# A change to a kernel

A Trainium2 kernel in Tile for eight cores. Each change is traced through the code before it is run; then its result is given, and at the end why.

## The inputs

From the reference program:

~~~python
D_MODEL = 1024
BATCH = 1
SEQ = 1024
DEPTH = 1
D_MIX = D_MODEL
ATT_HEADS = 8
ATT_HEAD_DIM = 64
ATT_WIDTH = ATT_HEADS * ATT_HEAD_DIM
DILATED_GROUPS = ((128, 1), (512, 4), (2048, 16))
ATT_BLOCK = 128
MLSTM_HEADS = 4
MLSTM_HEAD_DIM = 128
MLSTM_WIDTH = MLSTM_HEADS * MLSTM_HEAD_DIM
MLSTM_CHUNK = 64
MLSTM_CONV = 4
D_FF = 2816
FFN_CONV = 3
EPS = 1e-6
PROJ_WIDTH = 3 * ATT_WIDTH + 4 * MLSTM_WIDTH + 2 * MLSTM_HEADS
SPLITS = (ATT_WIDTH, 2 * ATT_WIDTH, 3 * ATT_WIDTH,
          3 * ATT_WIDTH + MLSTM_WIDTH, 3 * ATT_WIDTH + 2 * MLSTM_WIDTH,
          3 * ATT_WIDTH + 3 * MLSTM_WIDTH, 3 * ATT_WIDTH + 4 * MLSTM_WIDTH,
          3 * ATT_WIDTH + 4 * MLSTM_WIDTH + MLSTM_HEADS)
kernel_name = "hymba_dilated_mlstm_convffn"
_first_inputs = setup_float32
_narrow_inputs = setup_float32
~~~

The reference program's inputs, by name, type and shape, before any split over the cores:

~~~text
x: bfloat16 [1, 1024, 1024]
w_in: bfloat16 [1, 1024, 3592]
mlstm_conv_w: bfloat16 [1, 4, 1024]
mlstm_conv_b: bfloat16 [1, 1024]
mlstm_i_bias: bfloat16 [1, 4]
mlstm_f_bias: bfloat16 [1, 4]
att_out_norm_w: bfloat16 [1, 512]
mlstm_out_norm_w: bfloat16 [1, 512]
w_out: bfloat16 [1, 1024, 1024]
mixer_norm_w: bfloat16 [1, 1024]
ffn_norm_w: bfloat16 [1, 1024]
w_ffn_up: bfloat16 [1, 1024, 5632]
ffn_conv_w: bfloat16 [1, 3, 5632]
ffn_conv_b: bfloat16 [1, 5632]
w_ffn_down: bfloat16 [1, 2816, 1024]
final_norm_w: bfloat16 [1024]
~~~

## The kernel

This version passes the check below.

~~~python
import math
from contextlib import ExitStack
import ml_dtypes
import numpy as np
import concourse.bass as bass
from concourse import mybir
ACTF = mybir.ActivationFunctionType
ALU = mybir.AluOpType
AX = mybir.AxisListType
BF = mybir.dt.bfloat16
F32 = mybir.dt.float32
GROUPS = [list(range(8))]
EPS = 1e-6
NEG = -1e30
def input_shard_spec():
    return {
        "mlstm_i_bias": (None, ("core_a", "core_b")),
        "mlstm_f_bias": (None, ("core_a", "core_b")),
    }
def _bf16_round(v):
    u = np.asarray(v, np.float32).view(np.uint32)
    r = ((u + 0x7FFF + ((u >> 16) & 1)) & 0xFFFF0000).astype(np.uint32)
    return r.view(np.float32)
def _bias_table():
    best = None
    for k in range(-400, 400):
        t = float(_bf16_round(np.float32(k / 256.0)))
        e = 0.0
        for m in (2.0, 3.0):
            e = max(e, abs(float(_bf16_round(np.float32(t + math.log(m)))) - (t + math.log(m))))
        if best is None or e < best[0]:
            best = (e, t)
    t = best[1]
    return [NEG, t, t + math.log(2.0), t + math.log(3.0)]
def _consts():
    tab = np.array(_bias_table(), np.float32)
    a = np.arange(128)
    q = np.zeros((128, 1024), np.float32)
    qt = np.zeros((128, 1024), np.float32)
    for c in range(8):
        d = (7 - c) * 128 + a[:, None] - a[None, :]
        cnt = ((d >= 0) & (d <= 128)).astype(int) + ((d >= 0) & (d <= 512) & (d % 4 == 0)) + ((d >= 0) & (d % 16 == 0))
        m = tab[cnt]
        q[:, c * 128:(c + 1) * 128] = m
        qt[:, c * 128:(c + 1) * 128] = m.T
    ident = np.eye(128, dtype=np.float32)
    sel = np.zeros((8, 8, 128), np.float32)
    for i in range(8):
        sel[i, i, :] = 1.0
    tri = np.triu(np.ones((8, 8), np.float32), 1)
    b = ml_dtypes.bfloat16
    tm = np.where(a[:, None] > a[None, :], 0.0, 3e38)
    cb = np.concatenate([ident, -ident, q, qt, tm], axis=1).astype(b)
    return cb, ident, sel.reshape(8, 1024), tri
def kernel(tc, ins, outs):
    nc = tc.nc
    out = outs[0][0]
    x = ins["x"][0]
    w_in = ins["w_in"][0]
    w_out = ins["w_out"][0]
    w_up = ins["w_ffn_up"][0]
    w_dn = ins["w_ffn_down"][0]
    V_, S_, T_, G_ = nc.vector, nc.scalar, nc.tensor, nc.gpsimd
    ccb, cid, csel, ctri = _consts()
    cb_d = nc.inline_tensor(ccb, name="c_cb")
    id_d = nc.inline_tensor(cid, name="c_id")
    sel_d = nc.inline_tensor(csel, name="c_sel")
    tri_d = nc.inline_tensor(ctri, name="c_tri")
    pid = nc.partition_id()
    hid = pid // 2
    with ExitStack() as es:
        cp = es.enter_context(tc.sbuf_pool(name="cp", bufs=1))
        wk = es.enter_context(tc.sbuf_pool(name="wk", bufs=3))
        pp = es.enter_context(tc.psum_pool(name="pp", bufs=2))
        def bank(name):
            return pp.tile([128, 512], F32, name=name, tag="a", bufs=5)
        def small(shape, dt, name):
            return pp.tile(shape, dt, name=name, tag="s", bufs=3)
        def ct(shape, dt, name, tag=None):
            return cp.tile(shape, dt, name=name, tag=tag or name)
        mhalf = ct([128, 8], F32, "mhalf")
        V_.memset(mhalf[:], -0.5)
        warm = ct([128, 1], F32, "warm")
        S_.activation(warm[:], mhalf[:, 0:1], ACTF.Exp)
        X = ct([128, 8, 1024], BF, "X")
        W = ct([128, 8, 578], BF, "W")
        cbt = ct([128, 2432], BF, "cbt")
        trim = cbt[:, 2304:2432]
        idb, nidb, bq, bqt = cbt[:, 0:128], cbt[:, 128:256], cbt[:, 256:1280], cbt[:, 1280:2304]
        vec = ct([64, 128], BF, "vec")
        vec2 = ct([8, 352], BF, "vec2")
        V_.memset(vec[:], 0.0)
        sy, ac = nc.sync, nc.scalar
        def load_x(i):
            sy.dma_start(X[:, i, :], x[i * 128:(i + 1) * 128, :])
        def load_w(eng, o, n, s):
            eng.dma_start(W[:, :, o:o + n], w_in[:, bass.ds(s, n)].rearrange("(k p) c -> p k c", p=128))
        load_x(0)
        ac.dma_start(vec[0:8, :], ins["mixer_norm_w"][0].rearrange("(k p) -> k p", p=128))
        sy.dma_start(cbt[:, 0:256], cb_d[:, 0:256])
        load_x(1)
        load_w(ac, 384, 64, 1024 + pid * 64)
        load_w(ac, 448, 64, 2560 + pid * 64)
        load_x(2)
        load_w(ac, 512, 64, 3072 + pid * 64)
        load_x(3)
        load_w(sy, 576, 1, 3584 + hid)
        load_w(sy, 577, 1, 3588 + hid)
        idf = ct([128, 128], F32, "idf")
        sy.dma_start(idf[:], id_d[:])
        load_w(sy, 0, 64, pid * 64)
        load_w(sy, 64, 64, 512 + pid * 64)
        load_w(sy, 128, 128, 1536 + hid * 128)
        load_w(sy, 256, 128, 2048 + hid * 128)
        ibias = ct([128, 2], BF, "ibias")
        sy.dma_start(ibias[:, 0:1], ins["mlstm_i_bias"][0:1, 0:1].to_broadcast([128, 1]))
        sy.dma_start(ibias[:, 1:2], ins["mlstm_f_bias"][0:1, 0:1].to_broadcast([128, 1]))
        tri = ct([8, 8], F32, "tri")
        sy.dma_start(tri[:], tri_d[:])
        cw = ins["mlstm_conv_w"][0].rearrange("j (e c) -> e j c", e=2)
        sy.dma_start(vec[24:28, :], cw[0, :, bass.ds(hid * 128, 128)])
        sy.dma_start(vec[28:32, :], cw[1, :, bass.ds(hid * 128, 128)])
        sy.dma_start(vec[32:34, :], ins["mlstm_conv_b"][0].rearrange("(e c) -> e c", e=2)[:, bass.ds(hid * 128, 128)])
        sel = ct([8, 1024], F32, "sel")
        sy.dma_start(sel[:], sel_d[:])
        load_x(4)
        load_x(5)
        sy.dma_start(cbt[:, 256:1280], cb_d[:, 256:1280])
        load_x(6)
        load_x(7)
        sy.dma_start(cbt[:, 1280:], cb_d[:, 1280:])
        sy.dma_start(vec[8:16, :], ins["ffn_norm_w"][0].rearrange("(k p) -> k p", p=128))
        sy.dma_start(vec[16:24, 0:64], ins["att_out_norm_w"][0].rearrange("(k p) -> k p", p=64))
        sy.dma_start(vec[16:24, 64:128], ins["mlstm_out_norm_w"][0].rearrange("(k p) -> k p", p=64))
        sy.dma_start(vec[40:48, :], ins["final_norm_w"][:].rearrange("(k p) -> k p", p=128))
        fw = ins["ffn_conv_w"][0]
        fb = ins["ffn_conv_b"]
        for gv in range(2):
            sy.dma_start(vec2[4 * gv:4 * gv + 3, :], fw[:, bass.ds(gv * 2816 + pid * 352, 352)])
            sy.dma_start(vec2[4 * gv + 3:4 * gv + 4, :], fb[:, bass.ds(gv * 2816 + pid * 352, 352)])
        xown = ct([128, 1024], BF, "xown")
        for g in range(8):
            sy.dma_start(xown[g * 16:(g + 1) * 16, :], x[bass.ds(g * 128 + pid * 16, 16), :])
        WO = ct([128, 8, 1024], BF, "WO")
        sy.dma_start(WO[0:64], w_out[0:512, :].rearrange("(r p) c -> p r c", p=64))
        sy.dma_start(WO[64:128], w_out[512:1024, :].rearrange("(r p) c -> p r c", p=64))
        WU = ct([128, 8, 704], BF, "WU")
        sy.dma_start(WU[:, :, 0:352], w_up[:, bass.ds(pid * 352, 352)].rearrange("(k p) c -> p k c", p=128))
        sy.dma_start(WU[:, :, 352:704], w_up[:, bass.ds(2816 + pid * 352, 352)].rearrange("(k p) c -> p k c", p=128))
        wdr = w_dn.rearrange("(r q) c -> r q c", q=352)
        CN = (128, 128, 96)
        onesf = ct([128, 128], F32, "onesf")
        V_.memset(onesf[:], 1.0)
        onesb = ct([128, 128], BF, "onesb")
        V_.memset(onesb[:], 1.0)
        xT = [ct([128, 8, 512], BF, f"xT{e}") for e in range(2)]
        VV = ct([128, 8, 2, 65], BF, "VV")
        V_.memset(VV[:, :, :, 64:65], 1.0)
        thO = ct([128, 8, 64], F32, "thO")
        Z = ct([128, 2, 8], F32, "Z")
        V_.memset(Z[:], 0.0)
        qT = ct([65, 1024], BF, "qT")
        kT = ct([65, 1024], BF, "kT")
        G_.memset(kT[64:65, :], 1.0)
        G_.memset(qT[64:65, :], 0.0)
        m65 = ct([128, 8, 65], BF, "m65")
        G_.memset(m65[:], 0.0)
        zero8 = ct([8, 128], F32, "zero8")
        V_.memset(zero8[:], 0.0)
        pm = ct([1, 9], F32, "pm")
        V_.memset(pm[:], 0.0)
        I32 = mybir.dt.int32
        def rsqrt(dst, v, shape):
            G_.tensor_tensor(dst, v, mhalf[0:shape[0], 0:shape[1]], ALU.pow)
        V0 = ct([128, 8], F32, "V0")
        vp = small([128, 8], BF, "vp0")
        T_.transpose(vp[:], vec[0:8, :], idb[0:8, 0:8])
        V_.tensor_copy(V0[:], vp[:])
        def fold(eng, lo, hi, ks=range(8)):
            for k in ks:
                eng.tensor_scalar(W[:, k, lo:hi], W[:, k, lo:hi], V0[:, k:k + 1], None, op0=ALU.mult)
        ssx = ct([128, 8], F32, "ssx")
        rsx = ct([128, 8], F32, "rsx")
        rsh = ct([128, 8], F32, "rsh")
        rsB = [ct([128, 512], F32, f"rsB{e}", tag="rsB") for e in range(2)]
        def x_turn(i):
            e, l = i // 4, i % 4
            tp = small([128, 8, 128], BF, "tp")
            for k in range(8):
                T_.transpose(tp[:, k, :], X[:, i, k * 128:(k + 1) * 128], idb)
            yield
            V_.tensor_copy(xT[e][:, :, l * 128:(l + 1) * 128], tp[:])
            yield
        def x_sq(i):
            sq = wk.tile([128, 1024], BF, name="sq", bufs=1)
            S_.activation(sq[:], X[:, i, :], ACTF.Square, accum_out=ssx[:, i:i + 1])
        def x_rs(i):
            c = slice(i, i + 2)
            V_.tensor_scalar(ssx[:, c], ssx[:, c], 1.0 / 1024, EPS, op0=ALU.mult, op1=ALU.add)
            rsqrt(rsx[:, c], ssx[:, c], (128, 2))
        def half_scale(c):
            V_.tensor_scalar(rsh[:, c], rsx[:, c], 0.5, None, op0=ALU.mult)
        def tok_scale(e):
            p = bank("rp")
            for l in range(4):
                dg = wk.tile([128, 128], F32, name="dg", bufs=4)
                V_.tensor_scalar(dg[:], idf[:], rsx[:, e * 4 + l:e * 4 + l + 1], None, op0=ALU.mult)
                T_.matmul(p[:, l * 128:(l + 1) * 128], onesf[:], dg[:], start=True, stop=True)
                if l % 2 == 1:
                    yield
            S_.copy(rsB[e][:], p[:])
            yield
        def tm_tile(i):
            e, l = i // 4, i % 4
            tm = small([128, 194], F32, "tm")
            for k in range(8):
                T_.matmul(tm[:], xT[e][:, k, l * 128:(l + 1) * 128], W[:, k, 384:578], start=(k == 0), stop=(k == 7))
            r = rsx[:, i:i + 1]
            V_.tensor_scalar(Z[:, :, i:i + 1], tm[:, 192:194].unsqueeze(2), r, None, op0=ALU.mult)
            V_.tensor_scalar(VV[:, i, :, 0:64], tm[:, 0:128].rearrange("p (u c) -> p u c", u=2), r, None, op0=ALU.mult)
            S_.activation(thO[:, i, :], tm[:, 128:192], ACTF.Tanh, scale=rsh[:, i:i + 1])
        def proj(p, e, lo, hi):
            for k in range(8):
                T_.matmul(p[:], W[:, k, lo:hi], xT[e][:, k, :], start=(k == 0), stop=(k == 7))
        def qk(e):
            p = bank("pq")
            proj(p, e, 0, 128)
            yield
            sl = slice(e * 512, (e + 1) * 512)
            V_.scalar_tensor_tensor(qT[0:64, sl], p[0:64, :], 0.125, rsB[e][0:64, :], op0=ALU.mult, op1=ALU.mult)
            V_.tensor_tensor(kT[0:64, sl], p[64:128, :], rsB[e][64:128, :], ALU.mult)
            yield
        DT = ct([128, 8, 1024], BF, "DT")
        em = ct([128, 8], F32, "em")
        def gates(e):
            gz = wk.tile([128, 2, 8], F32, name="gz", bufs=1)
            for u in range(2):
                V_.tensor_scalar(gz[:, u, :], Z[:, u, :], ibias[:, u:u + 1], None, op0=ALU.add)
            zf = gz[:, 1, :]
            ga = wk.tile([128, 8], F32, name="ga", bufs=1)
            V_.scalar_tensor_tensor(ga[:], zf, -1.0, zf, op0=ALU.mult, op1=ALU.min)
            S_.activation(ga[:], ga[:], ACTF.Exp)
            yield
            y0 = wk.tile([128, 8], F32, name="y0", bufs=1)
            V_.tensor_scalar(y0[:], ga[:], -0.251, 0.94, op0=ALU.mult, op1=ALU.add)
            V_.tensor_tensor(y0[:], y0[:], ga[:], ALU.mult)
            ey = wk.tile([128, 8], F32, name="ey", bufs=1)
            S_.activation(ey[:], y0[:], ACTF.Exp)
            yield
            nd = wk.tile([128, 2, 8], F32, name="nd", bufs=1)
            V_.scalar_tensor_tensor(nd[:, 0, :], ga[:], 1.0, ey[:], op0=ALU.add, op1=ALU.subtract)
            V_.scalar_tensor_tensor(nd[:, 1, :], ga[:], 1.0, ey[:], op0=ALU.add, op1=ALU.add)
            V_.reciprocal(nd[:, 1, :], nd[:, 1, :])
            V_.tensor_tensor(nd[:, 0, :], nd[:, 0, :], nd[:, 1, :], ALU.mult)
            V_.scalar_tensor_tensor(y0[:], nd[:, 0, :], 2.0, y0[:], op0=ALU.mult, op1=ALU.add)
            lf = wk.tile([128, 8], F32, name="lf", bufs=1)
            V_.scalar_tensor_tensor(lf[:], zf, 0.0, y0[:], op0=ALU.min, op1=ALU.subtract)
            yield
            g1 = small([8, 2, 128], F32, "g1")
            T_.transpose(g1[:, 0, :], lf[:], idf[:])
            T_.transpose(g1[:, 1, :], gz[:, 0, :], idf[:])
            gr = wk.tile([8, 2, 128], F32, name="gr", bufs=1)
            V_.tensor_copy(gr[:], g1[:])
            F = wk.tile([8, 128], F32, name="F", bufs=1)
            V_.tensor_tensor_scan(F[:], gr[:, 0, :], zero8[:], 0.0, ALU.add, ALU.add)
            yield
            g2 = small([8, 1], F32, "g2")
            T_.matmul(g2[:], tri[:], F[:, 127:128], start=True, stop=True)
            V_.tensor_scalar(F[:], F[:], g2[:], None, op0=ALU.add)
            A = wk.tile([8, 128], F32, name="A", bufs=1)
            V_.tensor_tensor(A[:], gr[:, 1, :], F[:], ALU.subtract)
            M = wk.tile([8, 128], F32, name="M", bufs=1)
            V_.tensor_tensor_scan(M[:], zero8[:], A[:], 0.0, ALU.add, ALU.max)
            yield
            g3 = small([1, 8], F32, "g3")
            T_.transpose(g3[:], M[:, 127:128], idf[0:8, 0:8])
            V_.tensor_tensor_scan(pm[:, 1:9], zero8[0:1, 0:8], g3[:], 0.0, ALU.add, ALU.max)
            yield
            g4 = small([8, 1], F32, "g4")
            T_.transpose(g4[:], pm[:, 0:8], idf[0:1, 0:1])
            V_.tensor_scalar(M[:], M[:], g4[:], None, op0=ALU.max)
            fm = wk.tile([8, 128], F32, name="fm", bufs=1)
            V_.tensor_tensor(fm[:], F[:], M[:], ALU.add)
            yield
            g5 = small([128, 2, 8], F32, "g5")
            T_.transpose(g5[:, 0, :], A[:], idf[0:8, 0:8])
            T_.transpose(g5[:, 1, :], fm[:], idf[0:8, 0:8])
            Ac = wk.tile([128, 8], F32, name="Ac", bufs=1)
            V_.tensor_scalar(Ac[:], g5[:, 0, :], math.log(0.25 * 128 ** -0.5), None, op0=ALU.add)
            S_.activation(em[:, e * 4:e * 4 + 4], g5[:, 1, e * 4:e * 4 + 4], ACTF.Exp, scale=-1.0)
            yield
            Mb = bank("Mb")
            for l in range(4):
                i = e * 4 + l
                T_.matmul(Mb[:, l * 128:(l + 1) * 128], sel[:, i * 128:(i + 1) * 128], M[:], start=True, stop=True)
            yield
            for j in range(e * 4 + 4):
                lo = max(j * 128, e * 512)
                S_.activation(DT[:, j, lo:(e + 1) * 512], Mb[:, lo - e * 512:], ACTF.Exp, bias=Ac[:, j:j + 1], scale=-1.0)
            yield
            for j in range(e * 4 + 4):
                if j >= e * 4:
                    d = DT[:, j, j * 128:(j + 1) * 128]
                    V_.tensor_tensor(d, d, trim, ALU.min)
            yield
        mqk = [ct([128, 1024], BF, f"mqk{u}") for u in range(2)]
        UH = ct([128, 2, 515], F32, "UH")
        V_.memset(UH[:, :, 0:3], 0.0)
        VC = ct([128, 10], F32, "VC")
        def conv_weights():
            vp = small([128, 64], BF, "vp1")
            T_.transpose(vp[:], vec[:], idb[0:64, 0:64])
            V_.tensor_copy(VC[:], vp[:, 24:34])
        def mixconv(e, u):
            p = bank("pc")
            proj(p, e, 128 + u * 128, 256 + u * 128)
            yield
            w = lambda j: VC[:, 4 * u + j:4 * u + j + 1]
            U = UH[:, u, :]
            if e == 1:
                V_.tensor_copy(U[:, 0:3], U[:, 512:515])
            V_.tensor_tensor(U[:, 3:515], p[:], rsB[e][:], ALU.mult)
            yield
            y = wk.tile([128, 512], F32, name="y")
            S_.activation(y[:], U[:, 3:515], ACTF.Identity, scale=w(3), bias=VC[:, 8 + u:9 + u])
            yield
            for s in range(1, 4):
                V_.scalar_tensor_tensor(y[:], U[:, 3 - s:515 - s], w(3 - s), y[:], op0=ALU.mult, op1=ALU.add)
            th = wk.tile([128, 512], F32, name="th", bufs=2)
            S_.activation(th[:], y[:], ACTF.Tanh, scale=0.5)
            V_.scalar_tensor_tensor(mqk[u][:, e * 512:(e + 1) * 512], th[:], 1.0, y[:], op0=ALU.add, op1=ALU.mult)
            yield
        O4 = [ct([128, 4, 2, 65], F32, f"O4{e}") for e in range(2)]
        Y = [ct([128, 4, 130], BF, f"Y{e}") for e in range(2)]
        def chunks(i):
            n = (i + 1) * 128
            return [(c, min(c + 512, n)) for c in range(0, n, 512)]
        def att_tile(i):
            e, l = i // 4, i % 4
            n = (i + 1) * 128
            qs = slice(i * 128, (i + 1) * 128)
            prev = -3.0e38
            for (c, d) in chunks(i):
                Sb = bank("S")
                T_.matmul(Sb[:, 0:d - c], qT[:, qs], kT[:, c:d], start=True, stop=True)
                jk = wk.tile([128, 512], BF, name="jk", bufs=1)
                if d == n:
                    acc = m65[:, i, 64:65]
                else:
                    m1 = wk.tile([128, 1], F32, name="m1")
                    acc = m1[:]
                V_.tensor_tensor_reduce(out=jk[:, 0:d - c], in0=Sb[:, 0:d - c], in1=bq[:, 1024 - n + c:1024 - n + d],
                                        scale=1.0, scalar=prev, op0=ALU.add, op1=ALU.max, accum_out=acc)
                prev = acc
            yield
            mp = small([65, 128], F32, "mp")
            T_.matmul(mp[:], m65[:, i, :], nidb, start=True, stop=True)
            S_.copy(qT[64:65, qs], mp[64:65, :])
            yield
            PT = wk.tile([128, 8, 128], BF, name="PT", bufs=3)
            for (c, d) in chunks(i):
                ST = bank("ST")
                T_.matmul(ST[:, 0:d - c], idb, bqt[:, 1024 - n + c:1024 - n + d], start=True, stop=False)
                for j in range(c // 128, d // 128):
                    T_.matmul(ST[:, j * 128 - c:(j + 1) * 128 - c], kT[:, j * 128:(j + 1) * 128], qT[:, qs], start=False, stop=(j == d // 128 - 1))
                S_.activation(PT[:, c // 128:d // 128, :], ST[:, 0:d - c].rearrange("p (j t) -> p j t", t=128), ACTF.Exp)
            yield
            PM = wk.tile([128, 8, 128], BF, name="PM", bufs=2)
            for (c, d) in chunks(i):
                SM = bank("SM")
                for j in range(c // 128, d // 128):
                    T_.matmul(SM[:, j * 128 - c:(j + 1) * 128 - c], mqk[1][:, j * 128:(j + 1) * 128], mqk[0][:, qs], start=True, stop=True)
                V_.tensor_tensor(PM[:, c // 128:d // 128, :], SM[:, 0:d - c].rearrange("p (j t) -> p j t", t=128), DT[:, c // 128:d // 128, qs], ALU.mult)
            yield
            oa = small([128, 2, 65], F32, "oa")
            for j in range(i + 1):
                T_.matmul(oa[:, 0, :], PT[:, j, :], VV[:, j, 0, :], start=(j == 0), stop=(j == i))
            for j in range(i + 1):
                T_.matmul(oa[:, 1, :], PM[:, j, :], VV[:, j, 1, :], start=(j == 0), stop=(j == i))
            V_.tensor_copy(O4[e][:, l], oa[:])
            yield
        def epilogue(e):
            o = O4[e]
            sq = wk.tile([128, 4, 2, 64], F32, name="osq", tag="tap", bufs=2)
            S_.activation(sq[:], o[:, :, :, 0:64], ACTF.Square)
            s2 = wk.tile([128, 4, 2], F32, name="s2", bufs=1)
            V_.tensor_reduce(s2[:], sq[:], axis=AX.X, op=ALU.add)
            d2 = wk.tile([128, 4, 2], F32, name="d2", bufs=1)
            V_.scalar_tensor_tensor(d2[:, :, 1], o[:, :, 1, 64], -1.0, em[:, e * 4:e * 4 + 4], op0=ALU.mult, op1=ALU.max)
            V_.tensor_tensor(d2[:, :, 1], o[:, :, 1, 64], d2[:, :, 1], ALU.max)
            V_.tensor_copy(d2[:, :, 0], o[:, :, 0, 64])
            V_.tensor_tensor(d2[:], d2[:], d2[:], ALU.mult)
            V_.scalar_tensor_tensor(d2[:], d2[:], 64 * EPS, s2[:], op0=ALU.mult, op1=ALU.add)
            ra = wk.tile([128, 4], F32, name="ra", bufs=1)
            V_.tensor_scalar(ra[:], d2[:, :, 0], 1.0 / 64, None, op0=ALU.mult)
            rsqrt(ra[:], ra[:], (128, 4))
            V_.scalar_tensor_tensor(Y[e][:, :, 64:128], thO[:, e * 4:e * 4 + 4, :], 1.0, o[:, :, 1, 0:64], op0=ALU.add, op1=ALU.mult)
            V_.tensor_scalar(Y[e][:, :, 128:130].bitcast(F32), d2[:, :, 1:2], 1.0 / 128, None, op0=ALU.mult)
            V_.tensor_tensor(Y[e][:, :, 0:64], o[:, :, 0, 0:64], ra[:].unsqueeze(2).to_broadcast([128, 4, 64]), ALU.mult)
        R1 = [ct([64, 8, 130], BF, f"R1{e}") for e in range(2)]
        def exchange1(e):
            with tc.collective(replica_groups=GROUPS, shared_outs=[R1[e][:]], sems=1) as cc:
                (rv,) = cc.sems
                inc = cc.remote_dma_broadcast_einops(R1[e][:].bitcast(I32), Y[e][:].bitcast(I32), remote_sem=rv,
                                                     rearrange="R (S p) i f -> S (i p) R f", sizes={"S": 8, "p": 16})
                cc.wait_inc(rv, inc, acquire=[R1[e][:]])
        VB = ct([128, 16], F32, "VB")
        FNc = ct([128, 8], F32, "FNc")
        VF = [ct([128, 8], F32, f"VF{c}") for c in range(3)]
        def late_columns():
            vp = small([128, 64], BF, "vp2")
            T_.transpose(vp[:], vec[:], idb[0:64, 0:64])
            V_.tensor_copy(VB[:], vp[:, 8:24])
            V_.tensor_scalar(VB[64:128, 8:16], VB[64:128, 8:16], 0.5, None, op0=ALU.mult)
            V_.tensor_copy(FNc[:], vp[:, 40:48])
            for c in range(3):
                n = CN[c]
                vp = small([128, 8], BF, "vp3")
                T_.transpose(vp[0:n, :], vec2[:, c * 128:c * 128 + n], idb[0:8, 0:8])
                V_.tensor_copy(VF[c][0:n, :], vp[0:n, :])
        hres = [ct([128, 8, 64], F32, f"h{e}", tag=f"O4{e}") for e in range(2)]
        hT = [ct([128, 8, 64], BF, f"hT{e}") for e in range(2)]
        HT = [ct([128, 8, 8, 64], BF, f"HT{e}", tag=f"xT{e}") for e in range(2)]
        def outproj(e):
            r1 = R1[e]
            sp = r1[:, :, 128:130].bitcast(F32).rearrange("p (h u) o -> p h (u o)", u=2)
            rs4 = wk.tile([64, 4], F32, name="rs4", bufs=1)
            V_.tensor_tensor(rs4[:].unsqueeze(2), sp[:, :, 0:1], sp[:, :, 1:2], ALU.add)
            rsqrt(rs4[:], rs4[:], (64, 4))
            V_.tensor_tensor(r1[:, :, 64:128].rearrange("p (h u) c -> p h u c", u=2), r1[:, :, 64:128].rearrange("p (h u) c -> p h u c", u=2),
                             rs4[:].unsqueeze(2).unsqueeze(3).to_broadcast([64, 4, 2, 64]), ALU.mult)
            yp = small([128, 8, 64], BF, "yp")
            for r in range(8):
                T_.transpose(yp[:, r, :], r1[:, r, 0:128], idb[0:64, 0:64])
            yT = wk.tile([128, 8, 64], BF, name="yT", bufs=1)
            V_.tensor_tensor(yT[:], yp[:], VB[:, 8:16].unsqueeze(2).to_broadcast([128, 8, 64]), ALU.mult)
            po = bank("po")
            for dt in range(8):
                ds_ = slice(dt * 128, (dt + 1) * 128)
                T_.matmul(po[:, dt * 64:(dt + 1) * 64], xown[:, ds_], idb[:, e * 64:(e + 1) * 64], start=(dt == 0), stop=False)
                for r in range(8):
                    T_.matmul(po[:, dt * 64:(dt + 1) * 64], WO[:, r, ds_], yT[:, r, :], start=False, stop=(r == 7 and dt == 7))
            po3 = po[:].rearrange("p (d t) -> p d t", t=64)
            sq = wk.tile([128, 8, 64], BF, name="hsq", bufs=1)
            S_.activation(sq[:], po3, ACTF.Square)
            st = small([64, 1], F32, "st")
            for dt in range(8):
                T_.matmul(st[:], sq[:, dt, :], onesb[:, 0:1], start=(dt == 0), stop=(dt == 7))
            hr = wk.tile([64, 1], F32, name="hr")
            V_.tensor_scalar(hr[:], st[:], 1.0 / 1024, EPS, op0=ALU.mult, op1=ALU.add)
            rsqrt(hr[:], hr[:], (64, 1))
            hw = wk.tile([128, 8, 64], F32, name="hw", tag="tap", bufs=2)
            V_.tensor_tensor(hw[:], po3, VB[:, 0:8].unsqueeze(2).to_broadcast([128, 8, 64]), ALU.mult)
            rd = wk.tile([64, 64], F32, name="rd", bufs=1)
            V_.tensor_scalar(rd[:], idf[0:64, 0:64], hr[:], None, op0=ALU.mult)
            rb = small([128, 64], F32, "rb")
            T_.matmul(rb[:], onesf[0:64, :], rd[:], start=True, stop=True)
            V_.tensor_tensor(hT[e][:], hw[:], rb[:].unsqueeze(1).to_broadcast([128, 8, 64]), ALU.mult)
            S_.copy(hres[e][:], po3)
        def exchange2(e):
            with tc.collective(replica_groups=GROUPS, shared_outs=[HT[e][:]], sems=1) as cc:
                (rv,) = cc.sems
                inc = cc.remote_dma_broadcast_einops(HT[e][:].rearrange("p r k t -> p r (k t)"), hT[e][:].rearrange("p k t -> p (k t)"),
                                                     remote_sem=rv, repeat="R p f -> S p R f")
                cc.wait_inc(rv, inc, acquire=[HT[e][:]])
        AR = ct([128, 9, 8, 64], BF, "AR", tag="W")
        RB = ct([128, 3, 8, 64], BF, "RB")
        AT = [[AR[:, 3 * e + c] for c in range(3)] for e in range(2)]
        RT = [[AR[:, 6 + c] for c in range(3)], [RB[:, c] for c in range(3)]]
        uc = ct([128, 6, 2], F32, "uc")
        def up(e, c):
            n = CN[c]
            ys = []
            for gv in range(2):
                pu = bank("pu")
                o = gv * 352 + c * 128
                for k in range(8):
                    T_.matmul(pu[0:n, :], WU[:, k, o:o + n], HT[e][:, :, k, :].rearrange("d r (i p) -> d i r p", p=16),
                              start=(k == 0), stop=(k == 7))
                w = lambda j: VF[c][0:n, 4 * gv + j:4 * gv + j + 1]
                u = uc[0:n, 2 * c + gv, :]
                y = wk.tile([128, 512], F32, name="y")
                S_.activation(y[0:n, :], pu[0:n, :], ACTF.Identity, scale=w(2), bias=w(3))
                yb = wk.tile([128, 512], BF, name="yb", bufs=4)
                for s in (1, 2):
                    d = y if s == 1 else yb
                    V_.scalar_tensor_tensor(d[0:n, s:], pu[0:n, 0:512 - s], w(2 - s), y[0:n, s:], op0=ALU.mult, op1=ALU.add)
                    if e == 1:
                        V_.scalar_tensor_tensor(d[0:n, 0:s], u[:, 2 - s:2], w(2 - s), y[0:n, 0:s], op0=ALU.mult, op1=ALU.add)
                if e == 0:
                    V_.tensor_copy(yb[0:n, 0:2], y[0:n, 0:2])
                    V_.tensor_copy(u, pu[0:n, 510:512])
                ys.append(yb)
            sg = wk.tile([128, 512], BF, name="sg", bufs=2)
            S_.activation(sg[0:n, :], ys[0][0:n, :], ACTF.Silu)
            nat = lambda t: t[0:n, :].rearrange("q (i s p) -> q i s p", i=4, s=8)
            V_.tensor_tensor(AT[e][c][0:n].rearrange("q s (i p) -> q i s p", p=16), nat(sg), nat(ys[1]), ALU.mult)
        def ffn_up(e):
            with tc.collective(replica_groups=GROUPS, shared_outs=[RT[e][c][0:CN[c]] for c in range(3)], sems=3, stream="up") as cc:
                for c in range(3):
                    up(e, c)
                    n = CN[c]
                    inc = cc.remote_dma_broadcast_einops(RT[e][c][0:n], AT[e][c][0:n], remote_sem=cc.sems[c], rearrange="R q S t -> S q R t")
                    cc.wait_inc(cc.sems[c], inc, acquire=[RT[e][c][0:n]])
        OA = [ct([64, 8, 1024], BF, f"OA{e}", tag=("DT", "WO")[e]) for e in range(2)]
        WD = [ct([128, 8, 1024], BF, f"WD{c}", tag=("WD0", "WD1", "X")[c]) for c in range(3)]
        def load_wd():
            for c in range(3):
                n = CN[c]
                nc.sync.dma_start(WD[c][0:n], wdr[:, c * 128:c * 128 + n, :].rearrange("r p c -> p r c"))
        def down(e):
            pd = bank("pd")
            for c in range(3):
                n = CN[c]
                for r in range(8):
                    for dt in range(8):
                        T_.matmul(pd[:, dt * 64:(dt + 1) * 64], WD[c][0:n, r, dt * 128:(dt + 1) * 128], RT[e][c][0:n, r, :],
                                  start=(c == 0 and r == 0 and dt == 0), stop=(c == 2 and r == 7 and dt == 7))
            f = wk.tile([128, 8, 64], F32, name="f", tag="tap", bufs=2)
            V_.tensor_tensor(f[:], pd[:].rearrange("p (d t) -> p d t", t=64), hres[e][:], ALU.add)
            sq = wk.tile([128, 8, 64], BF, name="hsq", bufs=1)
            S_.activation(sq[:], f[:], ACTF.Square)
            fs = small([64, 1], F32, "fs")
            for dt in range(8):
                T_.matmul(fs[:], sq[:, dt, :], onesb[:, 0:1], start=(dt == 0), stop=(dt == 7))
            fb_ = wk.tile([128, 8, 64], BF, name="fb", tag="yT", bufs=1)
            V_.tensor_tensor(fb_[:], f[:], FNc[:].unsqueeze(2).to_broadcast([128, 8, 64]), ALU.mult)
            ft = small([64, 8, 128], BF, "ft")
            for dt in range(8):
                T_.transpose(ft[:, dt, :], fb_[:, dt, :], idb)
            fv = wk.tile([64, 1], F32, name="fv", bufs=1)
            V_.tensor_scalar(fv[:], fs[:], 1.0 / 1024, EPS, op0=ALU.mult, op1=ALU.add)
            fr = wk.tile([64, 1], F32, name="fr", bufs=1)
            rsqrt(fr[:], fv[:], (64, 1))
            O = wk.tile([64, 8, 128], BF, name="O", tag="PM", bufs=2)
            S_.activation(O[:, 0:4], ft[:, 0:4], ACTF.Identity, scale=fr[:])
            V_.tensor_scalar(O[:, 4:8], ft[:, 4:8], fr[:], None, op0=ALU.mult)
            with tc.collective(replica_groups=GROUPS, shared_outs=[OA[e][:]], sems=1, stream="out") as cc:
                (rv,) = cc.sems
                inc = cc.remote_dma_broadcast_einops(OA[e][:], O[:].rearrange("p d t -> p (d t)"), remote_sem=rv, repeat="R p f -> S p R f")
                cc.wait_inc(rv, inc, acquire=[OA[e][:]])
            ov = out.rearrange("(e i r p) c -> e i p r c", e=2, i=4, r=8)
            for i in range(4):
                (nc.sync if i % 2 == 0 else nc.scalar).dma_start(ov[e, i], OA[e][i * 16:(i + 1) * 16])
        hp = tc.high_priority
        def attend(tiles):
            gens = {i: att_tile(i) for i in tiles}
            a = tiles[0]
            for i, st in ((0, 1), (1, 1), (0, 2), (2, 1), (1, 2), (0, 1), (3, 1), (2, 2), (1, 1), (0, 1), (3, 2), (2, 1), (1, 1), (3, 1), (2, 1), (3, 1)):
                for _ in range(st):
                    next(gens[a + i])
        EN = mybir.EngineType
        def run(g):
            for _ in g:
                pass
        with tc.manual_schedule(engines={EN.PE, EN.DVE, EN.Activation}):
            for i in range(2):
                run(x_turn(i))
                x_sq(i)
            x_sq(2)
            run(x_turn(2))
            x_rs(0)
            x_sq(3)
            run(x_turn(3))
            x_rs(2)
            half_scale(slice(0, 4))
            fold(V_, 384, 578)
            tm_tile(0)
            fold(V_, 0, 128, range(4))
            tm_tile(1)
            fold(V_, 0, 128, range(4, 8))
            tm_tile(2)
            fold(V_, 128, 384, range(5))
            tm_tile(3)
            g, q, ts = gates(0), qk(0), tok_scale(0)
            m0, m1 = mixconv(0, 0), mixconv(0, 1)
            x4, x5, x6, x7 = [x_turn(i) for i in range(4, 8)]
            next(g)
            next(ts)
            next(g)
            next(ts)
            x_sq(4)
            next(x4)
            next(x5)
            next(g)
            fold(V_, 128, 384, range(5, 8))
            run(ts)
            next(q)
            next(g)
            next(x4)
            x_sq(5)
            next(m0)
            next(q)
            next(x5)
            next(g)
            x_sq(6)
            next(m1)
            next(x6)
            conv_weights()
            next(g)
            next(m0)
            next(g)
            next(m1)
            next(x6)
            next(x7)
            next(m0)
            next(g)
            next(g)
            next(g)
            next(m0)
            next(m1)
            x_rs(4)
            next(x7)
            next(g)
            next(m1)
            x_sq(7)
            x_rs(6)
            half_scale(slice(4, 8))
        for i in range(4, 8):
            tm_tile(i)
        run(tok_scale(1))
        load_wd()
        attend(range(0, 4))
        epilogue(0)
        exchange1(0)
        with hp():
            run(gates(1))
        late_columns()
        run(qk(1))
        run(mixconv(1, 0))
        run(mixconv(1, 1))
        with hp():
            outproj(0)
        exchange2(0)
        attend(range(4, 8))
        epilogue(1)
        exchange1(1)
        ffn_up(0)
        with hp():
            outproj(1)
        exchange2(1)
        down(0)
        ffn_up(1)
        down(1)
~~~

## The check

Each version is built for the chip and then run in the instruction-level simulator with its race detector on. The run must end, and the outputs must be finite and agree with the reference within bounds. A version can fail by a data race, a semaphore race, a deadlock, NaN or inf, wrong values, a read of memory that it has not written, or a refusal by the build. The simulator fills memory that was never written with NaN and refuses most reads of bytes that still belong to an earlier tile. Tile gives a tile its slot at its first write; tiles of one tag take their slots in the order in which the code first writes them, while other ready work may be reordered; a deadlock over slots is found when the kernel is built.

## Change 1, to the kernel above

~~~diff
--- before.py
+++ after.py
@@ -90,6 +90,7 @@
         vec = ct([64, 128], BF, "vec")
         vec2 = ct([8, 352], BF, "vec2")
         V_.memset(vec[:], 0.0)
+        vecc = ct([10, 128], BF, "vecc")
         sy, ac = nc.sync, nc.scalar
         def load_x(i):
             sy.dma_start(X[:, i, :], x[i * 128:(i + 1) * 128, :])
@@ -118,9 +119,9 @@
         tri = ct([8, 8], F32, "tri")
         sy.dma_start(tri[:], tri_d[:])
         cw = ins["mlstm_conv_w"][0].rearrange("j (e c) -> e j c", e=2)
-        sy.dma_start(vec[24:28, :], cw[0, :, bass.ds(hid * 128, 128)])
-        sy.dma_start(vec[28:32, :], cw[1, :, bass.ds(hid * 128, 128)])
-        sy.dma_start(vec[32:34, :], ins["mlstm_conv_b"][0].rearrange("(e c) -> e c", e=2)[:, bass.ds(hid * 128, 128)])
+        sy.dma_start(vecc[0:4, :], cw[0, :, bass.ds(hid * 128, 128)])
+        sy.dma_start(vecc[4:8, :], cw[1, :, bass.ds(hid * 128, 128)])
+        sy.dma_start(vecc[8:10, :], ins["mlstm_conv_b"][0].rearrange("(e c) -> e c", e=2)[:, bass.ds(hid * 128, 128)])
         sel = ct([8, 1024], F32, "sel")
         sy.dma_start(sel[:], sel_d[:])
         load_x(4)
@@ -189,7 +190,10 @@
             for k in range(8):
                 T_.transpose(tp[:, k, :], X[:, i, k * 128:(k + 1) * 128], idb)
             yield
-            V_.tensor_copy(xT[e][:, :, l * 128:(l + 1) * 128], tp[:])
+            if i < 6:
+                V_.tensor_copy(xT[e][:, :, l * 128:(l + 1) * 128], tp[:])
+            else:
+                S_.copy(xT[e][:, :, l * 128:(l + 1) * 128], tp[:])
             yield
         def x_sq(i):
             sq = wk.tile([128, 1024], BF, name="sq", bufs=1)
@@ -199,7 +203,7 @@
             V_.tensor_scalar(ssx[:, c], ssx[:, c], 1.0 / 1024, EPS, op0=ALU.mult, op1=ALU.add)
             rsqrt(rsx[:, c], ssx[:, c], (128, 2))
         def half_scale(c):
-            V_.tensor_scalar(rsh[:, c], rsx[:, c], 0.5, None, op0=ALU.mult)
+            G_.tensor_scalar(rsh[:, c], rsx[:, c], 0.5, None, op0=ALU.mult)
         def tok_scale(e):
             p = bank("rp")
             for l in range(4):
@@ -304,30 +308,34 @@
                     V_.tensor_tensor(d, d, trim, ALU.min)
             yield
         mqk = [ct([128, 1024], BF, f"mqk{u}") for u in range(2)]
-        UH = ct([128, 2, 515], F32, "UH")
+        UH = ct([128, 2, 516], BF, "UH")
+        CD = ct([128, 8, 128], BF, "CD")
         V_.memset(UH[:, :, 0:3], 0.0)
         VC = ct([128, 10], F32, "VC")
         def conv_weights():
-            vp = small([128, 64], BF, "vp1")
-            T_.transpose(vp[:], vec[:], idb[0:64, 0:64])
-            V_.tensor_copy(VC[:], vp[:, 24:34])
+            vp = small([128, 10], BF, "vp1")
+            T_.transpose(vp[:], vecc[:], idb[0:10, 0:10])
+            V_.tensor_copy(VC[:], vp[:])
+            for j in range(8):
+                G_.tensor_scalar(CD[:, j, :], idb, VC[:, j:j + 1], None, op0=ALU.mult)
         def mixconv(e, u):
             p = bank("pc")
             proj(p, e, 128 + u * 128, 256 + u * 128)
             yield
-            w = lambda j: VC[:, 4 * u + j:4 * u + j + 1]
             U = UH[:, u, :]
             if e == 1:
                 V_.tensor_copy(U[:, 0:3], U[:, 512:515])
             V_.tensor_tensor(U[:, 3:515], p[:], rsB[e][:], ALU.mult)
             yield
+            pv = bank("pv")
+            for j in range(4):
+                T_.matmul(pv[:], CD[:, 4 * u + j, :], U[:, j:j + 512], start=(j == 0), stop=(j == 3))
+            b = VC[:, 8 + u:9 + u]
             y = wk.tile([128, 512], F32, name="y")
-            S_.activation(y[:], U[:, 3:515], ACTF.Identity, scale=w(3), bias=VC[:, 8 + u:9 + u])
-            yield
-            for s in range(1, 4):
-                V_.scalar_tensor_tensor(y[:], U[:, 3 - s:515 - s], w(3 - s), y[:], op0=ALU.mult, op1=ALU.add)
+            S_.activation(y[:], pv[:], ACTF.Identity, bias=b)
             th = wk.tile([128, 512], F32, name="th", bufs=2)
             S_.activation(th[:], y[:], ACTF.Tanh, scale=0.5)
+            yield
             V_.scalar_tensor_tensor(mqk[u][:, e * 512:(e + 1) * 512], th[:], 1.0, y[:], op0=ALU.add, op1=ALU.mult)
             yield
         O4 = [ct([128, 4, 2, 65], F32, f"O4{e}") for e in range(2)]
@@ -357,7 +365,7 @@
             T_.matmul(mp[:], m65[:, i, :], nidb, start=True, stop=True)
             S_.copy(qT[64:65, qs], mp[64:65, :])
             yield
-            PT = wk.tile([128, 8, 128], BF, name="PT", bufs=3)
+            PT = wk.tile([128, 8, 128], BF, name="PT", bufs=4)
             for (c, d) in chunks(i):
                 ST = bank("ST")
                 T_.matmul(ST[:, 0:d - c], idb, bqt[:, 1024 - n + c:1024 - n + d], start=True, stop=False)
@@ -575,6 +583,7 @@
             g, q, ts = gates(0), qk(0), tok_scale(0)
             m0, m1 = mixconv(0, 0), mixconv(0, 1)
             x4, x5, x6, x7 = [x_turn(i) for i in range(4, 8)]
+            conv_weights()
             next(g)
             next(ts)
             next(g)
@@ -589,46 +598,69 @@
             next(g)
             next(x4)
             x_sq(5)
+            next(x6)
             next(m0)
             next(q)
             next(x5)
             next(g)
             x_sq(6)
+            next(x7)
             next(m1)
             next(x6)
-            conv_weights()
+            x_sq(7)
             next(g)
             next(m0)
-            next(g)
+            next(x7)
+            next(g)
+            x_rs(4)
             next(m1)
-            next(x6)
-            next(x7)
+            x_rs(6)
+            half_scale(slice(4, 8))
+            tm_tile(4)
+            next(g)
+            tm_tile(5)
+            next(g)
             next(m0)
-            next(g)
-            next(g)
+            tm_tile(6)
+            next(m1)
             next(g)
             next(m0)
             next(m1)
-            x_rs(4)
-            next(x7)
-            next(g)
-            next(m1)
-            x_sq(7)
-            x_rs(6)
-            half_scale(slice(4, 8))
-        for i in range(4, 8):
-            tm_tile(i)
-        run(tok_scale(1))
-        load_wd()
-        attend(range(0, 4))
-        epilogue(0)
-        exchange1(0)
-        with hp():
-            run(gates(1))
+            tm_tile(7)
+            next(g)
+        at = {i: att_tile(i) for i in range(8)}
+        g, q, ts = gates(1), qk(1), tok_scale(1)
+        m0, m1 = mixconv(1, 0), mixconv(1, 1)
+        def steps(*gs):
+            for v in gs:
+                next(v, None)
+        def urgent(v):
+            with hp():
+                next(v, None)
+        with tc.manual_schedule(engines={EN.PE}):
+            steps(at[0], at[1], at[2], at[3])
+            for _ in range(3):
+                urgent(g)
+            steps(at[0], at[1], at[0], at[1])
+            load_wd()
+            run(ts)
+            urgent(g)
+            steps(at[2], at[3], at[2], q)
+            urgent(g)
+            steps(at[0], at[1], at[0], at[3])
+            urgent(g)
+            steps(q, m0, at[2], at[1])
+            urgent(g)
+            steps(at[3], at[2], m0, m1, at[3])
+            epilogue(0)
+            exchange1(0)
+            urgent(g)
+            steps(m1)
+            urgent(g)
+            steps(m0, m0, m1, m1)
+            urgent(g)
+            urgent(g)
         late_columns()
-        run(qk(1))
-        run(mixconv(1, 0))
-        run(mixconv(1, 1))
         with hp():
             outproj(0)
         exchange2(0)
~~~

### Trace

1. Hunks in order.
- `vecc` [10,128] bf16 is a new SBUF tile.
- Three conv DMAs move from `vec[24:34]` to `vecc[0:10]`.
- `x_turn` evacuates tiles 6 and 7 on ScalarE.
- `half_scale` moves to GpSimd.
- `UH` becomes bf16 [128,2,516], and `CD` [128,8,128] bf16 is new.
- `conv_weights` transposes `vecc` and builds eight diagonals.
- `mixconv` uses four matmuls into a bank `pv`, and still has four stages.
- `PT` goes from 3 to 4 buffers.
- The first manual block is reordered and takes in `tm_tile(4..7)`.
- A second block, manual on PE only, interleaves attention 0..3 with `gates(1)`, `qk(1)`, `tok_scale(1)` and `mixconv(1,*)`.

2. `vecc`: is every row written before the transpose? Rows 0:4, 4:8 and 8:10 come from the three DMAs, all issued ahead of `conv_weights()`. `T_.transpose(vp[:], vecc[:], idb[0:10, 0:10])` gives [128,10]; ten 2-byte slots are an even count, so each pair fills one aligned word. `late_columns` still transposes all of `vec`; rows 24:34 hold zeros from `V_.memset(vec[:], 0.0)`, and it takes only columns 8:24 and 40:48.

3. ScalarE copy of `tp`: PSUM to SBUF, [128,8,128] to [128,8,128], legal. GpSimd `half_scale` reads `rsx` and writes `rsh`, both SBUF. The `CD` builders read `idb` and `VC`, also SBUF, so the rule that GpSimd cannot reach PSUM is not touched.

4. Convolution taps. Old: `U[:, 3 - s:515 - s]` times `w(3 - s)`, with s=0 on the activation. New: `CD[:, 4*u+j]` on `U[:, j:j+512]`. For j=0 columns 0..511, j=1 columns 1..512, j=3 columns 3..514: tap j at offset j, as before. Column 515 is never read. Columns 0:3 come from the memset for e=0 and from `U[:, 512:515]` for e=1. A diagonal as `lhsT` is its own transpose. Both operands are bf16, N=512 fp32 fills one bank, and start and stop fall on j=0 and j=3. The bias enters through `bias=b` before both the tanh and the product. The weights were bf16 already; only `U` gains one bf16 rounding, comparable with the bf16 `mqk` made from it.

5. Could the e=1 writes to `U` overtake e=0 matmuls? `m0`/`m1` of e=0 run stage 3 in the first block; the e=1 `V_` writes come later in code, so Tile adds the write-after-read wait.

6. First block, stage counts. `g` is advanced 11 times: 1 and 2 around `ts`, 3 before the fold, 4 after `q`, 5 after `x5`, 6 after `x_sq(7)`, 7 after `x7`, 8 after `tm_tile(4)`, 9 after `tm_tile(5)`, 10 after `m1`, 11 last. `gates` has 11 yields, so the trim is included. `m0` and `m1` get four each, `q` two, each `x_turn` two.

7. Tag "s", 3 slots, walked in code order. `x4` and `x5` hold two; `g1` takes the third and is released inside its stage. `x4` frees, `x6` takes; `x5` frees, `g2` passes through; `x7` takes beside `x6`. Then `x6` frees, `g3` passes, `x7` frees. The later `tm` and `g5` tiles open and close in one stage. Tag "a", 5 slots: `rp` closes before `pq`; at most `pq` and two `pc` overlap; later `Mb` overlaps with one `pv` at a time. No tile waits for a release that stands behind it.

8. Does `tm_tile(4..7)` spoil `gates(0)` through `Z`? Stage 1 copied `Z` into `gz` well before, and later stages use `gz`. `tm_tile(4)` follows `x_rs(4)`, `x_rs(6)` and `half_scale(slice(4, 8))`; squares 4..7 and turns 4..7 precede those. All its sources exist.

9. Second block, stages. `at[0]`..`at[3]` each get five advances: `at[0]` is 1, 2, 3, 4, 5, and `at[3]` ends with `next` after `m1`. `g` gets 3, then 4, 5, 6, 7, then 8 after `exchange1(0)`, 9 after `m1`, 10 and 11. `q` gets two, `m0` and `m1` four each. Nothing is left unrun.

10. Its slots. `PT`: tiles 0, 1, 2 live, 0 released, 3 taken: at most three of four. `PM` with two: 0 and 1, then 0 released before 2, 1 released before 3. Banks: `pq` held while `SM` and `ST` pass, then `pc` for `m0` and `m1`, then `Mb` with `pv`; under five. `y` (3) and `th` (2) hold one or two.

11. Shared tags. `rsB[1]` reuses the slot of `rsB[0]`, whose readers `qk(0)` and `mixconv(0,*)` are all earlier. `WD[2]` takes `X` after its last turn and square. `AR` takes `W` only in `ffn_up`, after `qk(1)` and `mixconv(1,*)`. `gates(1)` writes `DT` columns 512 on, while tiles 0..3 read below 512; `em[:, 4:8]` is disjoint from `em[:, 0:4]`. Generators `at[4..7]` are never started; `attend(range(4, 8))` makes its own.

12. Space. Growth, padded to 32 bytes: `vecc` +256, `UH` 4128 to 2080, `CD` +2048, `PT` +2048: net +2304. The total is close to the limit, so it is summed. cp: X 16384, W 9248, WO 16384, WU 11264, xT 16384, DT 16384, WD0 and WD1 32768 make 118816; the others (cbt 4864, sel 4096, qT/kT 4096, mqk 4096, O4 4160, R1 4160, RB 3072, Y 2080, VV 2080, UH 2064, xown, thO, rsB, CD and hT 2048 each, and small ones) bring it to 168484. wk: sq 2048, dg 2048, gates 3360, y 6144, th 4096, jk 1024, PT 8192, PM 4096, tap 4096, yb 4096, sg 2048, yT and hsq 2048, small ones 388: 43684. Together 212168, and padding of short tiles adds about 444: 212612. The Trainium skill gives roughly 208 KiB usable after the descriptor scratch, 212992 bytes. It fits with 380 bytes, a thin margin.

13. `exchange1(0)` and `hp()` now stand inside a block manual for PE. No printed line places exchange work on PE, and no later PE instruction in the block reads `R1[0]`. How the builder treats this nesting is not printed.

14. Weighing: no race, starved slot, unwritten read or wrong tap was found. The riskiest new access is the shifted read `U[:, j:j+512]` across the halo; `V_.tensor_copy(U[:, 0:3], U[:, 512:515])` ahead of the overwrite closes it. Remaining doubt lies in the 380-byte space margin and the exchange inside the manual block. The expected result is a pass.

Verdict before the run: it passes the check (chance of passing: 85 in 100).

### Result

The version passed the check.

## Why change 1 passed

A near version read memory that it had not written, or went out of bounds:

~~~text
concourse.bass_interp.WorkerFailure: Worker process crashed during simulation: 1 (exit code 1), 2 (exit code 1), 3 (exit code 1), 4 (exit code 1), 5 (exit code 1), 6 (exit code 1), 7 (exit code 1), 8 (exit code 1)
Worker 1 raised RuntimeError: Attempt to read data for sbuf tensor rsh_203 (id: 35) accessed memory that's uninitialized
(The other workers' errors are in this exception's `raised`, and on stderr.)
~~~

From that version to this one:

~~~diff
--- before.py
+++ after.py
@@ -91,4 +91,5 @@
         vec2 = ct([8, 352], BF, "vec2")
         V_.memset(vec[:], 0.0)
+        vecc = ct([10, 128], BF, "vecc")
         sy, ac = nc.sync, nc.scalar
         def load_x(i):
@@ -119,7 +120,7 @@
         sy.dma_start(tri[:], tri_d[:])
         cw = ins["mlstm_conv_w"][0].rearrange("j (e c) -> e j c", e=2)
-        sy.dma_start(vec[24:28, :], cw[0, :, bass.ds(hid * 128, 128)])
-        sy.dma_start(vec[28:32, :], cw[1, :, bass.ds(hid * 128, 128)])
-        sy.dma_start(vec[32:34, :], ins["mlstm_conv_b"][0].rearrange("(e c) -> e c", e=2)[:, bass.ds(hid * 128, 128)])
+        sy.dma_start(vecc[0:4, :], cw[0, :, bass.ds(hid * 128, 128)])
+        sy.dma_start(vecc[4:8, :], cw[1, :, bass.ds(hid * 128, 128)])
+        sy.dma_start(vecc[8:10, :], ins["mlstm_conv_b"][0].rearrange("(e c) -> e c", e=2)[:, bass.ds(hid * 128, 128)])
         sel = ct([8, 1024], F32, "sel")
         sy.dma_start(sel[:], sel_d[:])
@@ -203,5 +204,5 @@
             rsqrt(rsx[:, c], ssx[:, c], (128, 2))
         def half_scale(c):
-            V_.tensor_scalar(rsh[:, c], rsx[:, c], 0.5, None, op0=ALU.mult)
+            G_.tensor_scalar(rsh[:, c], rsx[:, c], 0.5, None, op0=ALU.mult)
         def tok_scale(e):
             p = bank("rp")
@@ -313,7 +314,7 @@
         VC = ct([128, 10], F32, "VC")
         def conv_weights():
-            vp = small([128, 64], BF, "vp1")
-            T_.transpose(vp[:], vec[:], idb[0:64, 0:64])
-            V_.tensor_copy(VC[:], vp[:, 24:34])
+            vp = small([128, 10], BF, "vp1")
+            T_.transpose(vp[:], vecc[:], idb[0:10, 0:10])
+            V_.tensor_copy(VC[:], vp[:])
             for j in range(8):
                 G_.tensor_scalar(CD[:, j, :], idb, VC[:, j:j + 1], None, op0=ALU.mult)
@@ -615,4 +616,5 @@
             next(m1)
             x_rs(6)
+            half_scale(slice(4, 8))
             tm_tile(4)
             next(g)
@@ -620,5 +622,4 @@
             next(g)
             next(m0)
-            half_scale(slice(4, 8))
             tm_tile(6)
             next(m1)
@@ -659,4 +660,5 @@
             steps(m0, m0, m1, m1)
             urgent(g)
+            urgent(g)
         late_columns()
         with hp():
~~~

The place where change 1 could most easily have broken is the order inside the first manual block. `tm_tile(i)` reads `rsh` in `S_.activation(thO[:, i, :], tm[:, 128:192], ACTF.Tanh, scale=rsh[:, i:i + 1])`. Columns 4 to 7 have one writer, `half_scale(slice(4, 8))`. In this version that call follows `x_rs(6)` and stands before `tm_tile(4)`.

Tile draws dependencies from the code as traced. A write that precedes the read gets a wait, and GpSimd writing for ScalarE is covered by it. A write that follows the read protects nothing. That comes from how Tile tracks accesses.

The near version shows what the line prevents. There `half_scale(slice(4, 8))` came after `tm_tile(5)` and a `next(m0)`, so `tm_tile(4)` and `tm_tile(5)` read `rsh` columns 4 and 5 unwritten. The message names sbuf tensor `rsh_203` as uninitialized, and the worker died there. It does not print the column; column 4 at `tm_tile(4)` is the likely first read.

The passing kernel before the change was protected by finishing the block with `half_scale(slice(4, 8))` and only then running `for i in range(4, 8): tm_tile(i)`. Change 1 moved those tiles inside the block, so the call had to move ahead of them.

On a chip. No chip run of this version is shown, and a pass in the simulator leaves that open.

The trace in hindsight. Step 8 decided it: it places `half_scale(slice(4, 8))` before `tm_tile(4)`. Step 14 then names the halo read of `U` as riskiest, whereas the near run broke at `rsh`.

Step 7 is false at "at most `pq` and two `pc` overlap": the second `next(q)` frees `pq` before `next(m1)` opens the second `pc`, so two banks is the most. Step 12 is false at "small ones 388": they sum to 384, and of about 212,800 usable bytes the margin is about 200 bytes rather than "380 bytes".

The stage counts of steps 6 and 9 recount correctly, with 11 advances for each `gates`. Step 13 rested on builder behaviour not printed. The pass settles that, and the space doubt, for this build.

To carry over. When a tile's work moves earlier inside a hand-ordered block, list every operand it reads and check that each column's only writer, here `half_scale(slice(4, 8))` for `rsh`, is traced ahead of the first reader.
